# A change to a kernel

A Trainium2 kernel in raw Bass. Each change is traced through the code before it is run; then its result is given, and at the end why.

## The inputs

From the reference program:

~~~python
D_MODEL = 1024
BATCH = 1
SEQ = 1024
DEPTH = 2
N_A_LAYERS = DEPTH // 2
N_B_LAYERS = DEPTH - N_A_LAYERS
CONV_WIDTH = 31
N_HEADS = 8
HEAD_DIM = D_MODEL // N_HEADS // 2
V_DIM = 2 * HEAD_DIM
QK_WIDTH = N_HEADS * 2 * HEAD_DIM
V_WIDTH = N_HEADS * V_DIM
D_FF = -(-(8 * D_MODEL) // (3 * 256)) * 256
Q_BLOCK = 128
EPS = 1e-6
kernel_name = "yoco_conformer_diffattn_alibi"
_drawn_inputs = setup_inputs
def setup_inputs(seed: int = 0) -> dict:
    key = jax.random.key(seed)
    ks = iter(jax.random.split(key, 32))
    f32 = jnp.float32
    def nrm(shape, scale):
        return jax.random.normal(next(ks), shape, f32) * scale
    def gain(shape):
        return 1.0 + nrm(shape, 0.02)
    D = D_MODEL
    return {
        "x": nrm((BATCH, SEQ, D), 1.0),
        "conv_norm_g": gain((N_A_LAYERS, D)),
        "pw1_w": nrm((N_A_LAYERS, D, 2 * D), D ** -0.5),
        "pw1_b": nrm((N_A_LAYERS, 2 * D), 0.02),
        "dw_w": nrm((N_A_LAYERS, CONV_WIDTH, D), CONV_WIDTH ** -0.5),
        "dw_b": nrm((N_A_LAYERS, D), 0.02),
        "conv_ln_g": gain((N_A_LAYERS, D)),
        "conv_ln_b": nrm((N_A_LAYERS, D), 0.02),
        "pw2_w": nrm((N_A_LAYERS, D, D), D ** -0.5),
        "pw2_b": nrm((N_A_LAYERS, D), 0.02),
        "kv_norm_g": gain((D,)),
        "w_k": nrm((D, QK_WIDTH), D ** -0.5),
        "w_v": nrm((D, V_WIDTH), D ** -0.5),
        "attn_norm_g": gain((N_B_LAYERS, D)),
        "w_q": nrm((N_B_LAYERS, D, QK_WIDTH), D ** -0.5),
        "lambda_q1": nrm((N_B_LAYERS, HEAD_DIM), 0.1),
        "lambda_k1": nrm((N_B_LAYERS, HEAD_DIM), 0.1),
        "lambda_q2": nrm((N_B_LAYERS, HEAD_DIM), 0.1),
        "lambda_k2": nrm((N_B_LAYERS, HEAD_DIM), 0.1),
        "subln_g": gain((N_B_LAYERS, V_DIM)),
        "w_o": nrm((N_B_LAYERS, V_WIDTH, D), V_WIDTH ** -0.5),
        "ffn_norm_g": gain((DEPTH, D)),
        "ffn_w1": nrm((DEPTH, D, D_FF), D ** -0.5),
        "ffn_w3": nrm((DEPTH, D, D_FF), D ** -0.5),
        "ffn_w2": nrm((DEPTH, D_FF, D), D_FF ** -0.5),
        "final_norm_g": gain((D,)),
    }
def setup_inputs(seed=0):
    import zlib
    import numpy as np
    out = dict(_drawn_inputs(seed))
    spreads = {}
    factors = {'conv_norm_g': 3.462,
     'pw1_b': 2.898,
     'conv_ln_g': 2.968,
     'conv_ln_b': 3.198,
     'kv_norm_g': 4.477,
     'attn_norm_g': 6.401,
     'lambda_k2': 4.003,
     'subln_g': 6.205,
     'ffn_norm_g': 2.88,
     'final_norm_g': 2.812}
    for name, (base, spread) in spreads.items():
        noise = np.random.default_rng([zlib.crc32(name.encode()), seed]).standard_normal(out[name].shape)
        drawn = base * np.exp(spread * noise) if base else spread * noise
        out[name] = __import__('jax').numpy.asarray(drawn.astype(out[name].dtype))
    for name, factor in factors.items():
        out[name] = (out[name] * factor).astype(out[name].dtype)
    return out
~~~

## The kernel

This version passes the check below. Parts that the changes do not touch are left out, as marked.

~~~python
import math
from contextlib import ExitStack
from dataclasses import dataclass
import concourse.bass as bass
from concourse import mybir
F32 = mybir.dt.float32
F32R = mybir.dt.float32r
F16 = mybir.dt.float16
ALU = mybir.AluOpType
ACT = mybir.ActivationFunctionType
AX_X = mybir.AxisListType.X
P = 128
D = 1024
T = 1024
HT = 512
KC = D // P
TB = T // P
# ... lines 18 to 21 left out
HEADS = 8
# ... lines 23 to 29 left out
LA, LB = 0, 1
# ... lines 31 to 49 left out
        for g, size in enumerate(self.sizes):
# ... lines 51 to 79 left out
WO0 = ATT0 + 3 * HEADS
# ... lines 81 to 102 left out
def square(v, k, hf=0):
# ... lines 104 to 106 left out
def squares_added(v, k, hf=0):
# ... lines 108 to 114 left out
STEPS = 5
MEAN_LAG = 2
# ... lines 117 to 156 stand in the diff
        if key not in bank:
            bank[key] = idle.pop(0)
            before[key] = holder[bank[key]]
            holder[bank[key]] = key
        if step == steps - 1:
# ... lines 162 to 167 stand in the diff
                     ("pw2_b", KC), ("ffn_norm_g", 2 * KC), ("kv_norm_g", KC), ("attn_norm_g", KC),
                     ("final_norm_g", KC), ("subln_g", 1)):
    VECS[_name] = (sum(r for _, r in VECS.values()), _rows)
NVEC = sum(r for _, r in VECS.values())
DWR = CW * KC // 2
KB = 1024
X_AT = 0
S_AT = 32 * KB
G_AT = S_AT + 64 * KB
# ... lines 177 to 179 left out
R_AT = RSTD_AT + 4 * KB
SMALL_AT = R_AT + 18 * KB
UP = PAD + HT
def trunk(nc, a, out):
    with ExitStack() as ctx:
        base = -(-nc.sbuf_base // 64) * 64
        def at(name, shape, dt, offset):
            return nc.alloc_sbuf_tensor_at(name, shape, dt, offset=base + offset)
        def sem(name):
            return ctx.enter_context(nc.semaphore(name))
        xrow = at("xrow", [P, TB, D], F32, X_AT)
        xT = at("xT", [P, TB, KC, P], F32, X_AT)
        Sh = at("Sh", [P, 2, KC, HT], F32R, S_AT)
        Sl = at("Sl", [P, 2, KC, HT], F32R, S_AT + 32 * KB)
# ... lines 194 to 220 left out
        ATh = at("ATh", [P, TB, 2 * P], F32R, G_AT)
        ATl = at("ATl", [P, TB, 2 * P], F32R, G_AT + 8 * KB)
        Qh = at("Qh", [P, T], F32R, G_AT + 16 * KB)
        Ql = at("Ql", [P, T], F32R, G_AT + 20 * KB)
        Kh = at("Kh", [P, T], F32R, G_AT + 24 * KB)
# ... lines 226 to 233 stand in the diff
        rstd = at("rstd", [P, 2, HT], F32, RSTD_AT)
        vS = at("vS", [P, T], F32, R_AT)
        bias = at("bias", [P, T], F16, R_AT + 4 * KB)
        sc0 = at("sc0", [P, 2, T], F32, R_AT + 6 * KB)
        sc1 = at("sc1", [P, T], F32, R_AT + 14 * KB)
        qS = at("qS", [P, T], F32, W_AT + 16 * KB)
        kS = at("kS", [P, T], F32, W_AT + 20 * KB)
        oback = at("oback", [P, 2, KC, HT], F32, S_AT + 32 * KB)
        o_dram = nc.dram_tensor("o_dram", (HEADS, P, T), F32, kind="Internal").ap()
        ident = at("ident", [P, P], F32, SMALL_AT)
# ... lines 244 to 249 stand in the diff
        lsum = small[:, 4:6]
# ... lines 251 to 257 stand in the diff
        xrs = small[:, 28:36]
        ps = nc.alloc_psum_tensor("ps", [P, 8, HT], F32)
        def col(name, k=0):
# ... lines 261 to 266 stand in the diff
        vec_in = sem("vec_in")
# ... lines 268 to 281 left out
        w_hi = sem("w_hi")
        w_lo = sem("w_lo")
# ... lines 284 to 311 left out
        bias_ok = sem("bias_ok")
        pj_mm = sem("pj_mm")
        pj_ev = sem("pj_ev")
        qk_hi = sem("qk_hi")
        qk_lo = sem("qk_lo")
# ... lines 317 to 319 left out
        att_s = sem("att_s")
        a_ok = sem("a_ok")
        tr_mm = sem("tr_mm")
        tr_hi = sem("tr_hi")
# ... lines 324 to 335 stand in the diff
        wo_ev = sem("wo_ev")
# ... lines 337 to 344 left out
        def flat(ap):
# ... lines 346 to 352 stand in the diff
            return BANK["r", j] if ("r", j) in BANK else 2 + j % 4
# ... lines 354 to 356 left out
        def down_size(b):
            for f in (F0A, F0B, F1):
                if f.block0 <= b < f.block0 + f.blocks():
                    for g, what, c, at_b in f.order():
                        if at_b == b and what == "w2":
                            return f.sizes[g]
            if b >= TAIL:
                return TAIL_SIZE
            return HEADS - 1 if WO0 <= b < WO0 + KC else KC
# ... lines 366 to 375 left out
        def _(sp):
# ... lines 377 to 388 left out
            def load(b, src):
                if b >= 2:
                    sp.wait_ge(w_lo, b - 1)
                sp.dma_start(raw[b % 2][:, 0:src.shape[1], :], src).then_inc(raw_in[b % 2], 16)
            pw1 = a["pw1_w"][0].rearrange("(k p) n -> p k n", p=P)
            pw2 = a["pw2_w"][0].rearrange("(k p) n -> p k n", p=P)
            def cols(w, n):
                return w[:, :, n * P:(n + 1) * P]
# ... lines 397 to 429 left out
            wv = a["w_v"].rearrange("(k p) n -> p k n", p=P)
# ... lines 431 to 465 stand in the diff
                sp.wait_ge(y_ok, t + 1)
                sp.dma_start(out[0, t * P:(t + 1) * P, :], yout[:, t, :]).then_inc(stored, 16)
            sp.wait_ge(stored, 16 * TB)
        @block.gpsimd
        def _(pool):
            pool.memset(ident[:, :], 0.0).then_inc(consts, 1)
            pool.memset(ones[:, :], 1.0).then_inc(consts, 1)
            pool.memset(eps, EPS).then_inc(consts, 1)
# ... lines 474 to 513 left out
        def _(act):
# ... lines 515 to 534 left out
            def hi(b):
# ... lines 536 to 544 left out
                    act.wait_ge(mm, results_through(TAIL - RING + (b - TAIL) // 2))
# ... lines 546 to 552 stand in the diff
                act.wait_ge(x_in[t], 16)
                act.activation(flat(sq[:, :, :]), xrow[:, t, :], ACT.Square,
                               accum_out=xss[:, t:t + 1]).then_inc(xss_ok, 1)
                act.wait_ge(xss_ok, t + 1)
                act.activation(xrs[:, t:t + 1], xss[:, t:t + 1], ACT.Sqrt, bias=eps, scale=1.0 / D).then_inc(xsd_ok, 1)
# ... lines 558 to 674 left out
            for n in range(2, KC):
                att_square(LB, n, F0B)
            root(5, LB, SUM_ATT_B)
            def att_split(h, r):
# ... lines 679 to 703 stand in the diff
                act.activation(Kh[:, cs], kS[:, cs], ACT.Copy).then_inc(qk_hi, 1)
            def exps(t, c):
                w = (t % TB + 1) * P
                act.wait_ge(s_ev, 2 * t + c + 1)
                v = (sc1[:, 0:w] if c else sc0[:, t % 2, 0:w])
                m = 2 * (t % 2) + c
                act.activation(v, v, ACT.Exp, bias=negmax[:, m:m + 1], scale=-1.0,
                               accum_out=rowsum[:, m:m + 1]).then_inc(e_ok, 1)
            def v_split(h, n):
                key = "v", h, n
                act.wait_ge(tr_mm, SPLIT_TURN[key] + 1)
                act.activation(flat(Vh[:, 4 * n:4 * n + 4, :]), ps[:, BANK[key], :], ACT.Copy).then_inc(tr_hi, 1)
            def weights_split(h, i, n):
                key = "w", h, i, n
                j0 = 4 * n
                nj = min(4, i + 1 - j0)
                act.wait_ge(tr_mm, SPLIT_TURN[key] + 1)
# ... lines 721 to 801 stand in the diff
                for hf in F1.halves:
                    act.wait_ge(wo_ev, 4 * KC)
                    act.activation(by_block(Sh[:, hf, n, :]), X(n, hf), ACT.Copy,
                                   scale=col("ffn_norm_g", KC + n)).then_inc(s_hi, 1)
# ... lines 806 to 821 left out
        def _(dve):
# ... lines 823 to 1056 left out
            def att_lo(h, r):
                b = att_block(h, r)
# ... lines 1059 to 1075 stand in the diff
                    dve.scalar_tensor_tensor(qS[:, cs], ps[:, BANK["p", h, m], :], Q_SHIFT, rstd[:, m % 2, :],
                                             ALU.mult, ALU.mult).then_inc(pj_ev, 1)
                else:
                    dve.tensor_tensor((kS, vS)[m // 2 - 1][:, cs], ps[:, BANK["p", h, m], :], rstd[:, m % 2, :],
                                      ALU.mult).then_inc(pj_ev, 1)
            def qk_low(h, hf):
                cs = slice(hf * HT, (hf + 1) * HT)
                for n, (lo, hi, st) in enumerate(((Ql, Qh, qS), (Kl, Kh, kS))):
                    dve.wait_ge(qk_hi, 4 * h + 2 * hf + n + 1)
                    dve.tensor_tensor(lo[:, cs], st[:, cs], hi[:, cs].bitcast(F32), ALU.subtract).then_inc(qk_lo, 1)
            def score_rows(t, c):
                i = t % TB
                w = (i + 1) * P
                b0 = (TB - 1 - i) * P
                dve.wait_ge(s_mm, 2 * t + c + 1)
                if c and t:
                    dve.wait_ge(a_ok, t)
                m = 2 * (t % 2) + c
                dve.tensor_tensor_reduce(sc1[:, 0:w] if c else sc0[:, t % 2, 0:w],
                                         flat(ps[:, 2 + 2 * c:4 + 2 * c, :])[:, 0:w], bias[:, b0:b0 + w],
                                         -QK_SCALE / Q_SHIFT, 3e38, ALU.add, ALU.min, negmax[:, m:m + 1]).then_inc(s_ev, 1)
            def att_weights(t):
# ... lines 1098 to 1111 stand in the diff
                dve.tensor_tensor(flat(Vl[:, 4 * n:4 * n + 4, :]), ps[:, BANK[key], :],
                                  flat(Vh[:, 4 * n:4 * n + 4, :]).bitcast(F32), ALU.subtract).then_inc(tr_ev, 1)
            def weights_low(h, i, n):
                key = "w", h, i, n
                j0 = 4 * n
                nj = min(4, i + 1 - j0)
                qs = slice((i % 2) * P, (i % 2 + 1) * P)
                dve.wait_ge(tr_hi, SPLIT_TURN[key] + 1)
# ... lines 1120 to 1232 stand in the diff
                    lo(F1.block0)
                    lo(F1.block0 + 1)
# ... lines 1235 to 1268 left out
        def _(pe):
            def transpose(dst, src, m=P):
                return pe.transpose(dst, src, ident[0:m, 0:m])
# ... lines 1272 to 1283 left out
            def product(dst, lh, ll, rh, rl, start, stop):
                pe.matmul(dst, ll, rh, start=start, stop=False)
                pe.matmul(dst, lh, rl, start=False, stop=False)
                return pe.matmul(dst, lh, rh, start=False, stop=stop)
# ... lines 1288 to 1436 left out
            def bank_free(key):
                b = BEFORE[key]
# ... lines 1439 to 1447 stand in the diff
                    pe.wait_ge(tr_ev, SPLIT_TURN[b] + 1)
            def project(h, m, k0, k1, turn=None):
                slot, hf = SLOT[m // 2], m % 2
                key = "p", h, m
                if k0 == 0:
                    pe.wait_ge(w_lo, att_block(h, m // 2) + 1)
                    bank_free(key)
                for k in range(k0, k1):
                    if turn is not None:
                        pe.wait_ge(s_lo, (OP_ATT + hf) * KC + k + 1)
                    ins = product(ps[:, BANK[key], :], Wh[slot][:, k, :], Wl[slot][:, k, :], Sh[:, hf, k, :],
                                  Sl[:, hf, k, :], k == 0, k == KC - 1)
                if k1 == KC:
                    ins.then_inc(pj_mm, 1)
            def scores(t):
                h, i = t // TB, t % TB
                qs = slice(i * P, (i + 1) * P)
                if i in (0, 4):
                    pe.wait_ge(qk_lo, 4 * h + 2 + i // 2)
                for c in range(2):
# ... lines 1468 to 1470 left out
                    for n0 in range(0, (i + 1) * P, HT):
                        n1 = min((i + 1) * P, n0 + HT)
                        ins = product(ps[:, 2 + 2 * c + n0 // HT, 0:n1 - n0], Qh[cp, qs], Ql[cp, qs],
                                      Kh[cp, n0:n1], Kl[cp, n0:n1], True, True)
# ... lines 1475 to 1481 stand in the diff
                ins.then_inc(tr_mm, 1)
            def weights_turn(h, i, n):
                key = "w", h, i, n
                t = TB * h + i
                pe.wait_ge(a_ok, t + 1)
                bank_free(key)
                for j in range(4 * n, min(4 * n + 4, i + 1)):
# ... lines 1489 to 1514 stand in the diff
                elif j < 2 * KC and ("r", j - 4) in BANK:
                    pe.wait_ge(s_ev, 2 * HEADS * TB)
# ... lines 1517 to 1548 stand in the diff
                t = TB * h + i
# ... lines 1550 to 1590 stand in the diff
                if i == 1:
# ... lines 1592 to 1649 left out
~~~

## The check

Each version is built for the chip and then run in the instruction-level simulator with its race detector on. The run must end, and the outputs must be finite and agree with the reference within bounds. A version can fail by a data race, a semaphore race, a deadlock, NaN or inf, wrong values, a read of memory that it has not written, or a refusal by the build. The simulator fills memory that was never written with NaN and refuses most reads of bytes that still belong to an earlier tile.

## Change 1, to the kernel above

~~~diff
--- before.py
+++ after.py
@@ -117,40 +117,56 @@
 CENTRE_AT, SUM_AT, ROOT_AT, SCALE_AT, SPLIT_AT = 55, 56, 60, 61, 63
 ATT_SPLIT_AT, ATT_ROOT_AT = 4, 14
 UP_END = F0A.blocks() - KC
-FILL = [(2, 2, 2, 2), (2, 2, 1, 0), (2, 2, 2, 0), (2, 2, 1, 0), (1, 1, 2, 1), (2, 1, 2, 1), (1, 1, 2, 1), (1, 2, 2, 3)]
-LAST_FILL = [(2, 2, 2, 2), (0, 0, 0, 0), (0, 0, 2, 1), (0, 2, 1, 0), (3, 3, 3, 2), (3, 2, 3, 2), (2, 2, 3, 2),
-             (0, 3, 3, 4)]
-LAST_DONE = [sum(map(sum, LAST_FILL[1:i + 1])) // (HEADS - 1) for i in range(TB)]
-MORDER = (5, 0, 1, 2, 3, 4)
-def projection(h, u):
-    if h == HEADS - 1 and u >= KC:
-        return ("r", (u - KC) // (HEADS - 1)), (u - KC) % (HEADS - 1), HEADS - 1
-    return ("p", h + (u >= KC), MORDER[u // KC]), u % KC, KC
+FILL = [(2, 2, 2, 2), (2, 2, 1, 0), (2, 2, 2, 0), (2, 2, 1, 0), (1, 1, 2, 1), (2, 1, 2, 1), (2, 1, 1, 1), (4, 2, 1, 1)]
+LAST_FILL = [(2, 2, 2, 1), (2, 2, 2, 1), (2, 2, 2, 1), (2, 2, 2, 1), (3, 2, 2, 1), (3, 2, 2, 1), (3, 2, 2, 1),
+             (5, 2, 2, 2)]
+LAST = HEADS - 1
+ORDER = [(0, 2, 1, 3, 4, 5)] + [(0, 1, 2, 3, 4, 5)] * (HEADS - 2) + [(0, 2, 4, 1, 3, 5)]
+RESULTS = [(n, LA) for n in range(4)] + [(n, LB) for n in range(4)] + [(n, hf) for n in range(4, KC) for hf in (LA, LB)]
+STORED = HEADS - 2
+OPERAND_AT = {(LAST - 1, 5): ((0, LA), (1, LA)), (LAST - 1, 6): ((2, LA), (3, LA)),
+              (LAST - 1, 7): ((4, LA), (5, LA), (6, LA)), (LAST, 0): ((0, LB), (1, LB), (2, LB)),
+              (LAST, 1): ((3, LB), (4, LB), (5, LB)), (LAST, 2): ((6, LB),), (LAST, 7): ((7, LA),)}
+WO_AT = {(LAST - 1, 6): 0, (LAST - 1, 7): 1, (LAST, 1): 2, (LAST, 2): 3}
+def projected_through(h, m):
+    return 6 * h + ORDER[h].index(m) + 1
+def result_at(n, hf):
+    return RESULTS.index((n, hf))
+def fill_table(h):
+    return LAST_FILL if h == LAST else FILL
+def unit(h, u):
+    if h == LAST:
+        return ("r", u // LAST), u % LAST, LAST
+    return ("p", h + 1, ORDER[h + 1][u // KC]), u % KC, KC
+def units(h, i, part):
+    u0 = sum(map(sum, fill_table(h)[:i])) + sum(fill_table(h)[i][:part])
+    return range(u0, u0 + fill_table(h)[i][part])
+def results_through_row(i):
+    return range(sum(map(sum, LAST_FILL[:i + 1])) // LAST)
+def results_in(i):
+    return range(len(results_through_row(i - 1)) if i else 0, len(results_through_row(i)))
+OUT_UNITS = LAST * 2 * KC
+OUT_DONE = sum(map(sum, LAST_FILL))
+OPERAND_END = min(2 * KC, len(results_through_row(TB - 1)) + 2)
 def row_parts(h, i):
-    table = LAST_FILL if h == HEADS - 1 else FILL
-    u = sum(map(sum, table[:i]))
     for part in range(4):
         if part == 1:
-            if i == 5:
-                yield ("o", h, 0), 0, 1
             yield ("w", h, i, 0), 0, 1
         if part == 2 and i < 2:
             yield ("v", h, i), 0, 1
-        if part == 3:
-            if i == 0 and h:
-                yield ("o", h - 1, 1), 0, 1
-            if i >= 4:
-                yield ("w", h, i, 1), 0, 1
-        for n in range(table[i][part]):
-            yield projection(h, u)
-            u += 1
+        if part == 3 and i >= 4:
+            yield ("w", h, i, 1), 0, 1
+        for u in units(h, i, part):
+            yield unit(h, u)
+    for k, hf in OPERAND_AT.get((h, i), ()):
+        yield ("b", k, hf), 0, 1
 def through_banks():
-    for m in (0, 2, 1, 3, 4):
+    for m in ORDER[0]:
         yield ("p", 0, m), 0, 1
     for h in range(HEADS):
         for i in range(TB):
             yield from row_parts(h, i)
-    yield ("o", HEADS - 1, 1), 0, 1
+    yield ("b", LAST, LB), 0, 1
 def plan():
     bank, before, idle, holder = {}, {}, [0, 1, 6], {0: None, 1: None, 6: None}
     for key, step, steps in through_banks():
@@ -162,6 +178,7 @@
             idle.append(bank[key])
     return bank, before
 BANK, BEFORE = plan()
+OPERAND_TURN = {key[1:]: n for n, key in enumerate(k for k in BANK if k[0] == "b")}
 SPLIT_TURN = {key: n for n, key in enumerate(k for k in BANK if k[0] in "wv")}
 VECS = {}
 for _name, _rows in (("conv_norm_g", KC), ("pw1_b", 2 * KC), ("dw_b", KC), ("conv_ln_g", KC), ("conv_ln_b", KC),
@@ -226,8 +243,7 @@
         Kl = at("Kl", [P, T], F32R, G_AT + 28 * KB)
         Vh = at("Vh", [P, TB, P], F32R, G_AT + 32 * KB)
         Vl = at("Vl", [P, TB, P], F32R, G_AT + 36 * KB)
-        ob = at("ob", [P, HT], F32, G_AT + 40 * KB)
-        rb = at("rb", [P, HT], F32, G_AT + 42 * KB)
+        orow = [at(f"orow{r}", [P, TB, P], F32, G_AT + 40 * KB + r * 4 * KB) for r in range(2)]
         raw = [at(f"raw{r}", [P, KC, P], F32, RAW_AT + r * 4 * KB) for r in range(2)]
         Wh = [at(f"Wh{r}", [P, KC, P], F32R, W_AT + r * 8 * KB) for r in range(RING)]
         Wl = [at(f"Wl{r}", [P, KC, P], F32R, W_AT + r * 8 * KB + 4 * KB) for r in range(RING)]
@@ -244,6 +260,7 @@
         ones = at("ones", [P, P], F32, SMALL_AT + 512)
         vec = at("vec", [P, NVEC], F32, SMALL_AT + 1024)
         small = at("small", [P, 48], F32, SMALL_AT + 1024 + 416)
+        stats = at("stats", [P, 48], F32, SMALL_AT + 1024 + 416 + 192)
         eps = small[:, 0:1]
         neg_lam = small[:, 1:2]
         sub_g = small[:, 2:3]
@@ -251,7 +268,6 @@
         lexp = small[:, 6:8]
         negmax = small[:, 8:12]
         rowsum = small[:, 12:16]
-        rrow = small[:, 16:18]
         rlam = small[:, 18:19]
         xss = small[:, 20:28]
         yss = small[:, 36:44]
@@ -261,6 +277,10 @@
             return vec[:, bass.ds(VECS[name][0] + k, 1)]
         def X(k, hf):
             return xT[:, 4 * hf:4 * hf + 4, k, :]
+        def shares(h, i):
+            return stats[:, h % 2 * 2 * TB + 2 * i:h % 2 * 2 * TB + 2 * i + 2]
+        def oss(h, i0, i1):
+            return stats[:, 4 * TB + h % 2 * TB + i0:4 * TB + h % 2 * TB + i1]
         def by_block(ap):
             return ap.rearrange("p (a b) -> p a b", b=P)
         consts = sem("consts")
@@ -324,12 +344,12 @@
         tr_ev = sem("tr_ev")
         pv_mm = sem("pv_mm")
         osq_ok = sem("osq_ok")
-        ov_mm = sem("ov_mm")
         ostd_ok = sem("ostd_ok")
         orec_ok = sem("orec_ok")
         o_ev = sem("o_ev")
         o_out = sem("o_out")
-        o_in = [sem(f"o_in{k}") for k in range(HEADS - 1)]
+        o_in = [[sem(f"o_in{hf}_{k}") for k in range(STORED)] for hf in range(2)]
+        o_tr = sem("o_tr")
         o_hi = sem("o_hi")
         o_lo = sem("o_lo")
         wo_mm = sem("wo_mm")
@@ -346,7 +366,6 @@
             return ap.rearrange("p a b -> p (a b)")
         Q_R, K_R, V_R = range(3)
         SLOT = {Q_R: 0, K_R: 1, V_R: 3}
-        FIRST_ORDER = (0, 2, 1, 3)
         def att_block(h, r):
             return ATT0 + 3 * h + r
         def wo_bank(j):
@@ -431,35 +450,34 @@
             def att_load(h, r):
                 if h < HEADS:
                     load(att_block(h, r), (wq, wk, wv)[r][:, :, h * P:(h + 1) * P])
-            def store(h, hf):
-                sp.wait_ge(o_ev, 2 * h + hf + 1)
-                sp.dma_start(o_dram[h, :, hf * HT:(hf + 1) * HT], ob[:, :]).then_inc(o_out, 16)
+            def store(h):
+                sp.wait_ge(o_ev, h + 1)
+                sp.dma_start(o_dram[h], flat(orow[h % 2][:, :, :])).then_inc(o_out, 16)
+            def read_back(hf):
+                sp.wait_ge(pj_mm, projected_through(LAST, 4 + hf))
+                sp.wait_ge(o_out, 16 * STORED)
+                for k in range(STORED):
+                    sp.dma_start(oback[:, hf, k, :], o_dram[k, :, hf * HT:(hf + 1) * HT]).then_inc(o_in[hf][k], 16)
             wo = a["w_o"][0]
-            wo_heads = wo[0:(HEADS - 1) * P, :].rearrange("(k p) n -> p k n", p=P)
+            wo_heads = wo[0:LAST * P, :].rearrange("(k p) n -> p k n", p=P)
             for r in (Q_R, K_R, V_R):
                 att_load(0, r)
             att_load(1, Q_R)
             att_load(1, K_R)
             for h in range(HEADS):
                 att_load(h + 1, V_R)
-                if h == HEADS - 1:
+                if h == LAST - 1:
                     for n in range(2):
                         load(WO0 + n, cols(wo_heads, n))
-                if h:
-                    store(h - 1, 1)
-                if h == HEADS - 1:
-                    sp.wait_ge(pj_mm, 6 * HEADS)
-                    for k in range(HEADS - 1):
-                        sp.wait_ge(o_out, 32 * (k + 1))
-                        sp.dma_start(oback[:, :, k, :], o_dram[k].rearrange("p (a b) -> p a b", b=HT)) \
-                            .then_inc(o_in[k], 16)
-                    for n in range(2, KC):
-                        load(WO0 + n, cols(wo_heads, n))
-                    load(WO0 + KC, wo[(HEADS - 1) * P:HEADS * P, :].rearrange("p (k n) -> p k n", n=P))
-                else:
-                    att_load(h + 2, Q_R)
-                    att_load(h + 2, K_R)
-                    store(h, 0)
+                if 0 < h <= STORED:
+                    store(h - 1)
+                att_load(h + 2, Q_R)
+                att_load(h + 2, K_R)
+                if h >= LAST - 1:
+                    read_back(h - LAST + 1)
+            for n in range(2, KC):
+                load(WO0 + n, cols(wo_heads, n))
+            load(WO0 + KC, wo[LAST * P:HEADS * P, :].rearrange("p (k n) -> p k n", n=P))
             ffn(F1)
             tail()
             for t in range(TB):
@@ -546,7 +564,7 @@
                 elif b >= F1.block0 + RING or RING <= b < F1.block0:
                     act.wait_ge(mm, results_through(b - RING))
                 elif b >= F1.block0:
-                    act.wait_ge(*{0: (wo_mm, 2 * KC - 2), 1: (wo_mm, 2 * KC), 2: (qk_lo, 4 * HEADS), 3: (wo_mm, 4 * KC)}[s])
+                    act.wait_ge(wo_mm, result_at(KC - 4 + s, LB) + 1 if s else 4 * KC)
                 act.activation(flat(ring_hi(b)), flat(raw[b % 2][:, 0:n, :]), ACT.Copy).then_inc(w_hi, 1)
             act.wait_ge(consts, 4)
             for t in range(TB):
@@ -679,25 +697,26 @@
                 b = att_block(h, r)
                 act.wait_ge(raw_ok, b - ATT0 + 1)
                 if h:
-                    act.wait_ge(pj_mm, 3 if (h, r) == (1, Q_R) else 6 * h - 6 + 2 * r + 2)
+                    act.wait_ge(pj_mm, max(projected_through(h - 1, 2 * r + hf) for hf in range(2)))
                 else:
                     act.wait_ge(mm, results_through(ATT0 - 1))
                 act.activation(flat(Wh[SLOT[r]]), flat(raw[b % 2]), ACT.Copy).then_inc(w_hi, 1)
-            def wo_split(j):
-                if j > KC:
+            def wo_split(n):
+                if n > KC:
                     return
-                b = WO0 + j
+                b = WO0 + n
                 act.wait_ge(raw_in[b % 2], 16 * (b // 2 + 1))
-                if j == KC:
-                    act.wait_ge(pj_mm, 6 * HEADS)
-                    act.activation(flat(Wh[3]), flat(raw[b % 2]), ACT.Copy).then_inc(w_hi, 1)
-                    return
-                act.wait_ge(*((pj_mm, 6 * HEADS) if j < 2 else (wo_mm, 2 * j - 2)))
-                act.activation(flat(Wh[j % 2][:, 0:HEADS - 1, :]), flat(raw[b % 2][:, 0:HEADS - 1, :]),
-                               ACT.Copy).then_inc(w_hi, 1)
+                if n >= 4:
+                    act.wait_ge(wo_mm, result_at(n - 4, LB) + 1)
+                elif n == 2:
+                    act.wait_ge(qk_lo, 4 * HEADS)
+                else:
+                    act.wait_ge(pj_mm, projected_through(LAST, (1, 3, None, 5)[n]))
+                size = down_size(b)
+                act.activation(flat(Wh[n % 4][:, 0:size, :]), flat(raw[b % 2][:, 0:size, :]), ACT.Copy).then_inc(w_hi, 1)
             def split_qk(h, hf):
                 cs = slice(hf * HT, (hf + 1) * HT)
-                act.wait_ge(pj_ev, 6 * h + (4 if h == 0 or hf else 3))
+                act.wait_ge(pj_ev, max(projected_through(h, hf), projected_through(h, 2 + hf)))
                 if h:
                     act.wait_ge(s_mm, 2 * TB * h)
                 act.activation(Qh[:, cs], qS[:, cs], ACT.Copy).then_inc(qk_hi, 1)
@@ -721,81 +740,79 @@
                 act.activation(ATh[:, j0:j0 + nj, (i % 2) * P:(i % 2 + 1) * P],
                                ps[:, BANK[key], 0:nj * P].rearrange("p (j q) -> p j q", q=P),
                                ACT.Copy).then_inc(tr_hi, 1)
-            def out_square(h, hf):
-                act.wait_ge(pv_mm, 4 * h + 2 * hf + 2)
-                if h == HEADS - 1 and hf:
-                    act.wait_ge(o_lo, HEADS)
-                elif h or hf:
-                    act.wait_ge(o_out, 16 * (2 * h + hf))
-                act.activation(ob[:, :], ps[:, 7, :], ACT.Square).then_inc(osq_ok, 1)
-            def out_root(h, hf):
-                act.wait_ge(ov_mm, 2 * h + hf + 1)
-                act.activation(rb[:, :], ps[:, BANK["o", h, hf], :], ACT.Sqrt, bias=eps,
-                               scale=1.0 / P).then_inc(ostd_ok, 1)
-            def out_again(k):
-                act.wait_ge(o_in[k], 16)
-                act.activation(Sh[:, :, k, :], oback[:, :, k, :], ACT.Copy, scale=sub_g).then_inc(o_hi, 1)
-            def out_last(hf):
-                act.wait_ge(o_ev, 2 * HEADS - 1 + hf)
-                act.activation(Sh[:, hf, HEADS - 1, :], ob[:, :], ACT.Copy, scale=sub_g).then_inc(o_hi, 1)
+            def out_row(h, i):
+                t = TB * h + i
+                o = ps[:, 7, i % 4 * P:(i % 4 + 1) * P]
+                act.wait_ge(pv_mm, t + 1)
+                if i == 0 and h >= 2:
+                    act.wait_ge(o_out, 16 * (h - 1))
+                act.activation(orow[h % 2][:, i, :], o, ACT.Copy, scale=shares(h, i)[:, 0:1])
+                act.activation(o, o, ACT.Square, scale=shares(h, i)[:, 0:1],
+                               accum_out=oss(h, i, i + 1)).then_inc(osq_ok, 1)
+            def out_root(h, i0, i1):
+                act.wait_ge(osq_ok, TB * h + i1)
+                act.activation(oss(h, i0, i1), oss(h, i0, i1), ACT.Sqrt, bias=eps, scale=1.0 / P).then_inc(ostd_ok, 1)
+            def operand_high(k, hf):
+                act.wait_ge(o_tr, OPERAND_TURN[k, hf] + 1)
+                act.activation(Sh[:, hf, k, :], ps[:, BANK["b", k, hf], :], ACT.Copy, scale=sub_g).then_inc(o_hi, 1)
             def row(h, i):
-                t, last = TB * h + i, h == HEADS - 1
-                if i == 5:
-                    out_root(h, 0)
+                t, last = TB * h + i, h == LAST
                 weights_split(h, i, 0)
-                if i == 0 and h:
-                    out_square(h - 1, 1)
+                if i:
+                    out_row(h, i - 1)
+                elif h:
+                    out_row(h - 1, TB - 1)
                 if i < TB - 1:
                     exps(t + 1, 0)
-                if i == 4:
-                    out_square(h, 0)
-                if i < TB - 1:
                     exps(t + 1, 1)
                 elif not last:
                     split_qk(h + 1, 0)
                 if i < 2:
                     v_split(h, i)
-                if i == 0 and h:
-                    out_root(h - 1, 1)
                 if i >= 4:
                     weights_split(h, i, 1)
-                if not last:
-                    if i in (0, 2):
-                        att_split(h + 1, K_R + i // 2)
-                    if i == 5 and h < HEADS - 2:
-                        att_split(h + 2, Q_R)
-                    if i == TB - 1:
-                        split_qk(h + 1, 1)
-                        exps(t + 1, 0)
-                        exps(t + 1, 1)
-                else:
-                    if i == 0:
-                        wo_split(0)
-                        wo_split(1)
-                    if 1 <= i < 4:
-                        for k in range(3 * i - 3, min(3 * i, HEADS - 1)):
-                            out_again(k)
-                    if i == 6:
-                        out_last(0)
-                    if i:
-                        for j in range(LAST_DONE[i - 1] // 2, LAST_DONE[i] // 2):
-                            wo_split(j + 2)
+                if i == 0 and h:
+                    out_root(h - 1, 4 if h == LAST else 0, TB)
+                if i == 4 and h >= LAST - 1:
+                    out_root(h, 0, 4)
+                if h == 0 and i == 0:
+                    att_split(1, K_R)
+                if i == 1 and not last:
+                    att_split(h + 1, V_R)
+                if i in (5, 6) and h < LAST - 1:
+                    att_split(h + 2, Q_R + i - 5)
+                for k, hf in OPERAND_AT.get((h, i), ()):
+                    operand_high(k, hf)
+                if (h, i) in WO_AT:
+                    wo_split(WO_AT[h, i])
+                if last:
+                    for j in results_in(i):
+                        if RESULTS[j][1]:
+                            wo_split(RESULTS[j][0] + 4)
+                elif i == TB - 1:
+                    split_qk(h + 1, 1)
+                    exps(t + 1, 0)
+                    exps(t + 1, 1)
             att_split(0, V_R)
-            att_split(1, Q_R)
             split_qk(0, 0)
             split_qk(0, 1)
+            att_split(1, Q_R)
             exps(0, 0)
             exps(0, 1)
             for h in range(HEADS):
                 for i in range(TB):
                     row(h, i)
-            out_square(HEADS - 1, 1)
-            out_root(HEADS - 1, 1)
-            j0 = LAST_DONE[TB - 1] // 2
-            wo_split(j0 + 2)
-            out_last(1)
-            for j in range(j0 + 1, KC):
-                wo_split(j + 2)
+            out_row(LAST, TB - 1)
+            out_root(LAST, 4, TB)
+            operand_done = False
+            for j in range(len(results_through_row(TB - 1)), 2 * KC):
+                if j == OPERAND_END and not operand_done:
+                    operand_high(LAST, LB)
+                    operand_done = True
+                if RESULTS[j][1]:
+                    wo_split(RESULTS[j][0] + 4)
+            if not operand_done:
+                operand_high(LAST, LB)
             hi(F1.block0)
             hi(F1.block0 + 1)
             for n in range(KC):
@@ -1059,17 +1076,16 @@
                 dve.wait_ge(w_hi, b + 1)
                 dve.tensor_tensor(flat(Wl[SLOT[r]]), flat(raw[b % 2]), flat(Wh[SLOT[r]]).bitcast(F32),
                                   ALU.subtract).then_inc(w_lo, 1)
-            def wo_lo(j):
-                if j > KC:
+            def wo_lo(n):
+                if n > KC:
                     return
-                b = WO0 + j
-                s, n = (3, KC) if j == KC else (j % 2, HEADS - 1)
+                b, size = WO0 + n, down_size(WO0 + n)
                 dve.wait_ge(w_hi, b + 1)
-                dve.tensor_tensor(flat(Wl[s][:, 0:n, :]), flat(raw[b % 2][:, 0:n, :]),
-                                  flat(Wh[s][:, 0:n, :]).bitcast(F32), ALU.subtract).then_inc(w_lo, 1)
-            def projected(h, m, turn=None):
+                dve.tensor_tensor(flat(Wl[n % 4][:, 0:size, :]), flat(raw[b % 2][:, 0:size, :]),
+                                  flat(Wh[n % 4][:, 0:size, :]).bitcast(F32), ALU.subtract).then_inc(w_lo, 1)
+            def projected(h, m):
                 cs = slice(m % 2 * HT, (m % 2 + 1) * HT)
-                dve.wait_ge(pj_mm, 6 * h + (m if turn is None else turn) + 1)
+                dve.wait_ge(pj_mm, projected_through(h, m))
                 if m < 4 and h:
                     dve.wait_ge(qk_lo, 4 * h)
                 if m < 2:
@@ -1098,14 +1114,13 @@
                 w = (t % TB + 1) * P
                 p0 = sc0[:, t % 2, 0:w]
                 m = 2 * (t % 2)
+                rr = shares(t // TB, t % TB)
                 dve.wait_ge(e_ok, 2 * t + 2)
-                dve.reciprocal(rrow, rowsum[:, m:m + 2]).then_inc(att_s, 1)
-                dve.wait_ge(att_s, 3 * t + 1)
-                dve.tensor_tensor(rlam, rrow[:, 1:2], neg_lam, ALU.mult).then_inc(att_s, 1)
-                dve.wait_ge(att_s, 3 * t + 2)
-                dve.tensor_scalar(sc1[:, 0:w], sc1[:, 0:w], rlam, None, ALU.mult).then_inc(att_s, 1)
-                dve.wait_ge(att_s, 3 * t + 3)
-                dve.scalar_tensor_tensor(p0, p0, rrow[:, 0:1], sc1[:, 0:w], ALU.mult, ALU.add).then_inc(a_ok, 1)
+                dve.reciprocal(rr, rowsum[:, m:m + 2]).then_inc(att_s, 1)
+                dve.wait_ge(att_s, 2 * t + 1)
+                dve.tensor_scalar(rlam, rowsum[:, m:m + 1], rr[:, 1:2], neg_lam, ALU.mult, ALU.mult).then_inc(att_s, 1)
+                dve.wait_ge(att_s, 2 * t + 2)
+                dve.scalar_tensor_tensor(p0, sc1[:, 0:w], rlam, p0, ALU.mult, ALU.add).then_inc(a_ok, 1)
             def v_low(h, n):
                 key = "v", h, n
                 dve.wait_ge(tr_hi, SPLIT_TURN[key] + 1)
@@ -1120,113 +1135,99 @@
                 dve.tensor_tensor(ATl[:, j0:j0 + nj, qs],
                                   ps[:, BANK[key], 0:nj * P].rearrange("p (j q) -> p j q", q=P),
                                   ATh[:, j0:j0 + nj, qs].bitcast(F32), ALU.subtract).then_inc(tr_ev, 1)
-            def out_recip(h, hf, part):
-                v = rb[:, part * (HT // 2):(part + 1) * (HT // 2)]
-                dve.wait_ge(ostd_ok, 2 * h + hf + 1)
-                dve.reciprocal(v, v).then_inc(orec_ok, 1)
-            def out_norm(h, hf):
-                dve.wait_ge(orec_ok, 4 * h + 2 * hf + 2)
-                dve.tensor_tensor(ob[:, :], ps[:, 7, :], rb[:, :], ALU.mult).then_inc(o_ev, 1)
-            def out_again_low(k):
-                dve.wait_ge(o_hi, k + 1)
-                dve.scalar_tensor_tensor(Sl[:, :, k, :], oback[:, :, k, :], sub_g, Sh[:, :, k, :].bitcast(F32), ALU.mult, ALU.subtract).then_inc(o_lo, 1)
-            def out_last_low(hf):
-                k = HEADS - 1
-                dve.wait_ge(o_hi, k + hf + 1)
-                dve.scalar_tensor_tensor(Sl[:, hf, k, :], ob[:, :], sub_g, Sh[:, hf, k, :].bitcast(F32),
-                                         ALU.mult, ALU.subtract).then_inc(o_lo, 1)
+            def out_norm(h, i0, i1, turn):
+                o = orow[h % 2][:, i0:i1, :]
+                dve.wait_ge(ostd_ok, turn + 1)
+                dve.reciprocal(oss(h, i0, i1), oss(h, i0, i1)).then_inc(orec_ok, 1)
+                dve.wait_ge(orec_ok, turn + 1)
+                dve.tensor_tensor(o, o, oss(h, i0, i1).unsqueeze(2).to_broadcast([P, i1 - i0, P]),
+                                  ALU.mult).then_inc(o_ev, 1)
+            def operand_low_part(k, hf):
+                dve.wait_ge(o_hi, OPERAND_TURN[k, hf] + 1)
+                dve.scalar_tensor_tensor(Sl[:, hf, k, :], ps[:, BANK["b", k, hf], :], sub_g,
+                                         Sh[:, hf, k, :].bitcast(F32), ALU.mult, ALU.subtract).then_inc(o_lo, 1)
             def add_out(j):
-                hf, n = (j % 2, j // 2) if j < 2 * KC else (j // KC - 2, j % KC)
+                n, hf = RESULTS[j] if j < 2 * KC else (j % KC, j // KC - 2)
                 dve.wait_ge(wo_mm, j + 1)
                 if j >= 2 * KC:
-                    dve.wait_ge(wo_ev, 2 * n + hf + 1)
+                    dve.wait_ge(wo_ev, result_at(n, hf) + 1)
                 dve.tensor_tensor(X(n, hf), by_block(ps[:, wo_bank(j), :]), X(n, hf), ALU.add).then_inc(wo_ev, 1)
             def evacuate(h, i, part):
-                if h < HEADS - 1 or i == 0:
-                    u0 = sum(map(sum, FILL[:i])) + sum(FILL[i][:part])
-                    for q in range(u0 // KC, (u0 + FILL[i][part]) // KC):
-                        projected(h + (q > 0), MORDER[q])
-                else:
-                    u0 = sum(map(sum, LAST_FILL[1:i])) + sum(LAST_FILL[i][:part])
-                    for j in range(u0 // (HEADS - 1), (u0 + LAST_FILL[i][part]) // (HEADS - 1)):
-                        add_out(j)
+                for u in units(h, i, part):
+                    key, step, steps = unit(h, u)
+                    if step == steps - 1:
+                        if key[0] == "r":
+                            add_out(key[1])
+                        else:
+                            projected(key[1], key[2])
             def row(h, i):
-                t, last = TB * h + i, h == HEADS - 1
+                t, last = TB * h + i, h == LAST
                 att_weights(t)
                 if i < TB - 1:
                     score_rows(t + 1, 0)
                     score_rows(t + 1, 1)
-                if i == 1 and h:
-                    out_recip(h - 1, 1, 0)
-                    out_recip(h - 1, 1, 1)
-                    out_norm(h - 1, 1)
-                if i == 5:
-                    out_recip(h, 0, 0)
                 evacuate(h, i, 0)
                 weights_low(h, i, 0)
                 evacuate(h, i, 1)
                 if i < 2:
                     v_low(h, i)
-                if i == 5:
-                    out_recip(h, 0, 1)
-                    out_norm(h, 0)
                 if i == TB - 1 and not last:
                     qk_low(h + 1, 0)
                 evacuate(h, i, 2)
                 if i >= 4:
                     weights_low(h, i, 1)
-                if i == TB - 1 and not last:
+                evacuate(h, i, 3)
+                if i == 1 and h:
+                    out_norm(h - 1, 4 if last else 0, TB, h if last else h - 1)
+                if i == 5 and h >= LAST - 1:
+                    out_norm(h, 0, 4, h if h == LAST - 1 else h + 1)
+                if h == 0 and i == 0:
+                    att_lo(1, K_R)
+                if i == 1 and not last:
+                    att_lo(h + 1, V_R)
+                if i in (5, 6) and h < LAST - 1:
+                    att_lo(h + 2, Q_R + i - 5)
+                for k, hf in OPERAND_AT.get((h, i), ()):
+                    operand_low_part(k, hf)
+                if (h, i) in WO_AT:
+                    wo_lo(WO_AT[h, i])
+                if last:
+                    for j in results_in(i):
+                        if RESULTS[j][1]:
+                            wo_lo(RESULTS[j][0] + 4)
+                elif i == TB - 1:
                     qk_low(h + 1, 1)
-                evacuate(h, i, 3)
-                if not last:
-                    if i in (0, 2):
-                        att_lo(h + 1, K_R + i // 2)
-                    if i == 5 and h < HEADS - 2:
-                        att_lo(h + 2, Q_R)
-                    if i == TB - 1:
-                        dve.wait_ge(bias_ok, 2 * (h + 1) + 4)
-                        score_rows(t + 1, 0)
-                        score_rows(t + 1, 1)
-                else:
-                    if i == 0:
-                        wo_lo(0)
-                        wo_lo(1)
-                    if 1 <= i < 4:
-                        for k in range(3 * i - 3, min(3 * i, HEADS - 1)):
-                            out_again_low(k)
-                    if i == 6:
-                        out_last_low(0)
-                    if i:
-                        for j in range(LAST_DONE[i - 1], LAST_DONE[i]):
-                            if j % 2:
-                                wo_lo(j // 2 + 2)
-            for turn, m in enumerate(FIRST_ORDER):
+                    dve.wait_ge(bias_ok, 2 * (h + 1) + 4)
+                    score_rows(t + 1, 0)
+                    score_rows(t + 1, 1)
+            for turn, m in enumerate(ORDER[0][:4]):
                 if turn == 2:
                     recip(5, LB)
                     dve.wait_ge(rstd_ok, 6)
-                projected(0, m, turn)
-            att_lo(0, V_R)
-            att_lo(1, Q_R)
-            projected(0, 4)
+                    att_lo(0, V_R)
+                projected(0, m)
             qk_low(0, 0)
             qk_low(0, 1)
+            projected(0, 4)
+            att_lo(1, Q_R)
             dve.wait_ge(bias_ok, 4)
             score_rows(0, 0)
             score_rows(0, 1)
+            projected(0, 5)
             for h in range(HEADS):
                 for i in range(TB):
                     row(h, i)
-            j0 = LAST_DONE[TB - 1]
-            for j in range(j0, 2 * KC):
-                if j == j0 + 2:
-                    out_recip(HEADS - 1, 1, 0)
-                    out_recip(HEADS - 1, 1, 1)
-                    out_norm(HEADS - 1, 1)
-                if j == j0 + 3:
-                    out_last_low(1)
+            out_norm(LAST, 4, TB, LAST + 2)
+            operand_done = False
+            for j in range(len(results_through_row(TB - 1)), 2 * KC):
+                if j == OPERAND_END:
+                    operand_low_part(LAST, LB)
+                    operand_done = True
                 add_out(j)
-                if j % 2:
-                    wo_lo(j // 2 + 2)
+                if RESULTS[j][1]:
+                    wo_lo(RESULTS[j][0] + 4)
+            if not operand_done:
+                operand_low_part(LAST, LB)
             for j in range(2 * KC, 4 * KC):
                 add_out(j)
                 if j == 2 * KC + 1:
@@ -1439,9 +1440,9 @@
                 if b is None:
                     pe.wait_ge(add_ok, 6 * KC)
                 elif b[0] == "p":
-                    pe.wait_ge(pj_ev, 6 * b[1] + (FIRST_ORDER.index(b[2]) if b[1] == 0 and b[2] < 4 else b[2]) + 1)
-                elif b[0] == "o":
-                    pe.wait_ge(ostd_ok, 2 * b[1] + b[2] + 1)
+                    pe.wait_ge(pj_ev, projected_through(b[1], b[2]))
+                elif b[0] == "b":
+                    pe.wait_ge(o_lo, OPERAND_TURN[b[1:]] + 1)
                 elif b[0] == "r":
                     pe.wait_ge(wo_ev, b[1] + 1)
                 else:
@@ -1475,7 +1476,7 @@
                     ins.then_inc(s_mm, 1)
             def v_turn(h, n):
                 key = "v", h, n
-                pe.wait_ge(pj_ev, 6 * h + 5 + n)
+                pe.wait_ge(pj_ev, projected_through(h, 4 + n))
                 bank_free(key)
                 for j in range(4):
                     ins = transpose(ps[:, BANK[key], j * P:(j + 1) * P], vS[:, (4 * n + j) * P:(4 * n + j + 1) * P])
@@ -1489,26 +1490,29 @@
                     ins = transpose(ps[:, BANK[key], (j - 4 * n) * P:(j - 4 * n + 1) * P],
                                     sc0[:, t % 2, j * P:(j + 1) * P])
                 ins.then_inc(tr_mm, 1)
-            def values(h, pair):
-                i = 2 * pair + 1
-                q0 = pair % 2 * 2 * P
+            def values(h, i):
+                t = TB * h + i
+                qs = slice(i % 2 * P, (i % 2 + 1) * P)
                 pe.wait_ge(tr_ev, SPLIT_TURN["w", h, i, i // 4] + 1)
-                if pair == 0:
-                    pe.wait_ge(tr_ev, SPLIT_TURN["v", h, 0] + 1)
-                if pair == 2:
-                    pe.wait_ge(tr_ev, SPLIT_TURN["v", h, 1] + 1)
-                if pair % 2 == 0 and 2 * h + pair // 2:
-                    pe.wait_ge(o_ev, 2 * h + pair // 2)
+                if i in (0, 4):
+                    pe.wait_ge(tr_ev, SPLIT_TURN["v", h, i // 4] + 1)
+                if t >= 4:
+                    pe.wait_ge(osq_ok, t - 3)
                 for j in range(i + 1):
-                    c0 = P if j == i else 0
-                    ins = product(ps[:, 7, q0 + c0:q0 + 2 * P], Vh[:, j, :], Vl[:, j, :],
-                                  ATh[:, j, c0:2 * P], ATl[:, j, c0:2 * P], j == 0, j == i)
+                    ins = product(ps[:, 7, i % 4 * P:(i % 4 + 1) * P], ATh[:, j, qs], ATl[:, j, qs], Vh[:, j, :],
+                                  Vl[:, j, :], j == 0, j == i)
                 ins.then_inc(pv_mm, 1)
-            def out_sum(h, hf):
-                key = "o", h, hf
-                pe.wait_ge(osq_ok, 2 * h + hf + 1)
+            def operand_turn(k, hf):
+                key = "b", k, hf
+                if k < STORED:
+                    pe.wait_ge(o_in[hf][k], 16)
+                else:
+                    pe.wait_ge(o_ev, STORED + 2 * (k - STORED) + hf + 1)
                 bank_free(key)
-                pe.matmul(ps[:, BANK[key], :], ones[:, :], ob[:, :], start=True, stop=True).then_inc(ov_mm, 1)
+                for j in range(4):
+                    src = oback[:, hf, k, j * P:(j + 1) * P] if k < STORED else orow[k % 2][:, 4 * hf + j, :]
+                    ins = transpose(ps[:, BANK[key], j * P:(j + 1) * P], src)
+                ins.then_inc(o_tr, 1)
             def out_free(j):
                 if ("r", j) in BANK:
                     bank_free(("r", j))
@@ -1517,32 +1521,29 @@
                 else:
                     pe.wait_ge(wo_ev, j - 3)
             def out_product(u):
-                j, k = u // (HEADS - 1), u % (HEADS - 1)
-                n, hf = j // 2, j % 2
+                j, k = u // LAST, u % LAST
+                n, hf = RESULTS[j]
                 if k == 0:
                     pe.wait_ge(w_lo, WO0 + n + 1)
                     out_free(j)
-                if n == 0:
-                    pe.wait_ge(o_lo, k + 1)
-                ins = product(ps[:, wo_bank(j), :], Wh[n % 2][:, k, :], Wl[n % 2][:, k, :], Sh[:, hf, k, :],
-                              Sl[:, hf, k, :], k == 0, k == HEADS - 2)
-                if k == HEADS - 2:
+                pe.wait_ge(o_lo, OPERAND_TURN[k, hf] + 1)
+                ins = product(ps[:, wo_bank(j), :], Wh[n % 4][:, k, :], Wl[n % 4][:, k, :], Sh[:, hf, k, :],
+                              Sl[:, hf, k, :], k == 0, k == LAST - 1)
+                if k == LAST - 1:
                     ins.then_inc(wo_mm, 1)
             def out_last(j):
                 hf, n = j // KC - 2, j % KC
-                k = HEADS - 1
+                k = LAST
                 pe.wait_ge(w_lo, WO0 + KC + 1)
-                pe.wait_ge(o_lo, k + hf + 1)
+                pe.wait_ge(o_lo, OPERAND_TURN[k, hf] + 1)
                 out_free(j)
-                product(ps[:, wo_bank(j), :], Wh[3][:, n, :], Wl[3][:, n, :], Sh[:, hf, k, :], Sl[:, hf, k, :],
+                product(ps[:, wo_bank(j), :], Wh[0][:, n, :], Wl[0][:, n, :], Sh[:, hf, k, :], Sl[:, hf, k, :],
                         True, True).then_inc(wo_mm, 1)
             def fill(h, i, part):
-                table = LAST_FILL if h == HEADS - 1 else FILL
-                u0 = sum(map(sum, table[:i])) + sum(table[i][:part])
-                for u in range(u0, u0 + table[i][part]):
-                    key, k, _ = projection(h, u)
+                for u in units(h, i, part):
+                    key, k, _ = unit(h, u)
                     if key[0] == "r":
-                        out_product(u - KC)
+                        out_product(u)
                     else:
                         project(key[1], key[2], k, k + 1)
             def row(h, i):
@@ -1550,41 +1551,39 @@
                 if i < TB - 1:
                     scores(t + 1)
                 fill(h, i, 0)
-                if i == 0 and h:
-                    values(h - 1, 3)
-                if i in (2, 4, 6):
-                    values(h, i // 2 - 1)
-                if i == 5:
-                    out_sum(h, 0)
+                if i:
+                    values(h, i - 1)
+                elif h:
+                    values(h - 1, TB - 1)
                 weights_turn(h, i, 0)
                 fill(h, i, 1)
                 if i < 2:
                     v_turn(h, i)
                 fill(h, i, 2)
-                if i == 0 and h:
-                    out_sum(h - 1, 1)
                 if i >= 4:
                     weights_turn(h, i, 1)
                 fill(h, i, 3)
-                if i == TB - 1 and h < HEADS - 1:
+                for k, hf in OPERAND_AT.get((h, i), ()):
+                    operand_turn(k, hf)
+                if i == TB - 1 and h < LAST:
                     scores(t + 1)
-            for turn, m in enumerate(FIRST_ORDER):
+            for turn, m in enumerate(ORDER[0]):
                 if turn == 2:
                     sum_up(SUM_ATT_B)
-                project(0, m, 0, KC, turn)
-            project(0, 4, 0, KC)
-            scores(0)
+                project(0, m, 0, KC, turn if turn < 4 else None)
+                if turn == 4:
+                    scores(0)
             for h in range(HEADS):
                 for i in range(TB):
                     row(h, i)
-            last = (HEADS - 1) * 2 * KC
-            done = sum(map(sum, LAST_FILL[1:]))
-            for u in range(done, last):
-                if u == done + 3:
-                    values(HEADS - 1, 3)
-                if u == done + 7:
-                    out_sum(HEADS - 1, 1)
+            for u in range(OUT_DONE, OUT_UNITS):
+                if u == OUT_DONE + 3:
+                    values(LAST, TB - 1)
+                if u == OPERAND_END * LAST:
+                    operand_turn(LAST, LB)
                 out_product(u)
+            if OPERAND_END == 2 * KC:
+                operand_turn(LAST, LB)
             for j in range(2 * KC, 4 * KC):
                 out_last(j)
             def beside_f1(i):
~~~

### Trace

1. Hunks in order.
- Tables: `FILL`, `LAST_FILL`, `ORDER`, `RESULTS`, `OPERAND_AT`, `WO_AT`. The bank plan for banks 0, 1, 6 now has "b" keys and no "o" keys.
- `ob`/`rb` become `orow[0..1]` at G_AT+40 and +44 KB. `stats` is added (48 fp32), and `rrow` goes.
- `ov_mm` goes. `o_in` becomes 2x6 semaphores, and `o_tr` is new.
- SP: one store per head, and read-back by half.
- ACT/DVE/PE: output rows are now [query, dv] in quarters of bank 7, RMS per row, transposed operands, and W_o through four slots.

2. Space. `stats` starts at SMALL_AT+1632 and ends at +1824. Its columns are `shares` 0..31 and `oss` 32..47, so it fits its own 48. `vec` needs 97 columns (388 B) of 416. RAW_AT's definition is left out, so neither the total nor `orow[1]` against `raw` can be formed; nothing printed contradicts a 48 KB G region.

3. Counts. `FILL` rows sum to 8,5,6,5,5,6,5,8 = 48 = 6*8, so each head projects exactly the next. `LAST_FILL` gives 7,7,7,7,8,8,8,11 = 63 = 9*7. Thus results 0..8 sit in banks 0/1/6, `OPERAND_END` = 11, `OUT_UNITS` = 112.

4. Bank plan against PE order. The plan yields part 0, w0, part 1, v, part 2, w1, part 3, then "b". PE `row` does the same. The prologue has six "p" keys in `ORDER[0]`; (0,3) reuses bank 0 after `pj_ev` 1, (0,4) bank 1 after 2, (0,5) bank 6 after 3. DVE evacuates 0,2,1,3, then 4, then 5 after `score_rows(0)`. PE issues `scores(0)` before project 5, so no cycle forms.

5. Head-to-head weights. Splits run 1K (0,0), 1V (0,1), 2Q (0,5), 2K (0,6), up to 7V (6,1), in block order. At (h,5), Q waits for projections 0,1 of h+1, unit 16 of 35. At (h,6), K waits for unit 32, reached by row 5. For the last head, V starts at unit 16, in row 2 of head 6, after the split in row 1. This closes.

6. Can oback overwrite live Sl? `read_back(0)` waits for `projected_through(7, 4)` = 45. `ORDER[7]` is (0,2,4,1,3,5), so all LA projections are done by 45. `read_back(1)` waits for 48. Later `Sl[:, hf, k, :]` overwrites oback[k] only after `o_tr`, then `o_hi`. This closes.

7. Values. `values(h,i)` takes lhsT = ATh[j, qs] and rhs = Vh[j], giving [query, dv]. ATh parity i%2 is rewritten only after `weights_turn(h,i)`, which PE issues after `values(h,i-1)`; MATMULs complete in program order. Vh is rewritten after `v_turn(h,0)`, behind `values(h-1,7)`. The weights lack 1/r0: p0 + sc1*(r0*neg_lam/r1). ACT multiplies by `shares[...,0:1]` = 1/r0, restoring the old value. `att_s` is now two per t, with waits 2t+1 and 2t+2. This agrees.

8. Norm. `ostd_ok` counts 1..6 for heads 0..5, 7 at (6,4), 8 at (7,0), 9 at (7,4), 10 at the end. `out_norm` turns 0..5, 6 at (6,5), 7 at (7,1), 8 at (7,5), and LAST+2 = 9 match. `o_ev` runs in step; operand (6,LA) waits 7, (6,LB) 8, (7,LA) 9, (7,LB) 10. All match.

9. Reuse of orow. `out_row(h,0)` waits for `o_out` 16*(h-1), meaning stores 0..h-2. Could store h-1 fill that count? Its `out_norm` follows DVE `v_low(h,1)`, which needs ACT `v_split(h,1)`, behind that very wait. It cannot. Transposing each 128x128 block of the read-back gives [dv, query], where `sub_g` is per partition; this is right.

10. W_o slots. Blocks 0,1,3 follow the last Q, K, V projections. Block 2 lies on qS/kS and waits for `qk_lo` 32. Blocks 4..7 are split in rows 4..7 after results 4..7. Block 8 waits for `wo_mm` 10 and uses slot 0. LB operands of heads 0 to 6 are finished by row 2, before result 4 starts at unit 28 in row 4.

11. Is there a cycle at F1? ACT slot 0 now waits for `wo_mm` 32, while DVE does `lo(F1.block0)` and the next one after j = 17. If either used slot 0, it would hang. In the old code slot 3 carried the 4*KC wait and passed, so neither is slot 3. The 24 attention blocks and 9 W_o blocks put F1.block0 one slot after ATT0's. With 32 convolution blocks and FFN groups of 44 + 8g blocks, that is slot 1, then 2. The slot expression is left out, but this count fits the old table. Waits 12 and 14 are then satisfiable.

12. Tail. PE does `values(7,7)` at unit 66, result 10 without needing `wo_ev`, then the operand turn at unit 77. DVE's `out_norm` meanwhile needs only `pv_mm` 64 through ACT. Results 9..12 wait for `s_ev` 128, result 13 for `wo_ev` 10, after the operand. ACT's `wo_split(8)` needs result 9 only. No cycle.

13. Bank 7. ACT reads and rewrites quarter (i-1)%4 while PE may write quarter i%4: `pe.wait_ge(osq_ok, t - 3)` protects only the same quarter. Is the neighbour ordered? For i = 2, `values` waits for `tr_ev` of w(h,2,0), whose ACT split comes just before `out_row(h,1)`; no printed wait closes that. The bytes are disjoint, but the Trainium skill's PSUM page says different addresses in one bank and quadrant still collide if simultaneous. In time, ACT does `out_row` straight after the split, two 128-element operations. PE meanwhile does four units of three 512-column matmuls, `scores`, and two more units before `values(h,2)`. Overlap is unlikely, though not excluded by semaphore. From i = 4, the wait for w(h,i,1) orders it.

14. `out_row` issues a read of `o`, then an in-place Square, with only the second incrementing. The Trainium skill describes ScalarE as strict FIFO, so the second's increment covers the first too; the second does not read the first's output, but it overwrites what the first reads, and no wait stands between them. `start=True` on another quarter clears bits, not data, and each quarter's group ends before the next begins.

15. Weighing: semaphore counts, plan order, aliases and algebra close. The riskiest new access is the bank-7 sharing of step 13; same-quarter reuse is closed by `osq_ok, t - 3`, and the neighbouring quarter only by timing for small i. A detector demanding bank-level order would report that first. The unseen G bound is second. The forecast is a pass, with a bank conflict as the main alternative.

Verdict before the run: it passes the check (chance of passing: 68 in 100).

### Result

The version failed with a data race.

~~~text
PsumBankConflict: PSUM bank conflict (core 0): PE WRITE(ps) and the earlier Activation WRITE(ps) both use PSUM bank 7, partitions 0-31, and nothing orders them: the earlier instruction is Activation instruction #467 and engine PE is only synchronized with Activation instructions through #465.
Prior Instruction I-2038 : ACT Activation out=[dt.float32@ps_set+3584:[[4096, 128], [1, 128]], dt.float32@stats_124_set+32:[[48, 128], [1, 1]]] in=[dt.float32@ps_set+3584:[[4096, 128], [1, 128]], 0, dt.float32@stats_124_set:[[48, 128], [1, 1]], 0] func=ActivationFunctionType.Square  update:S[osq_ok]++1
Current Instruction I-13072 :  PE Matmult wait:S[tr_ev]>=3 out=[dt.float32@ps_set+3712:[[4096, 128], [1, 128]]] in=[dt.float32r@Vh_98_set:[[1024, 128], [1, 128]], dt.float32r@ATl_93_set+128:[[2048, 128], [1, 128]]] start_tensor_calc=True stop_tensor_calc=False tile_size=(128, 128) tile_position=(0, 0) 
~~~

## Trying a fix

Step 13 found it: ACT #467 is the Square of `out_row(0, 0)` at `ps`+3584, and the PE write at +3712 is `values(0, 1)`. `tr_ev` 3 synchronizes PE only through #465, and `t - 3` guards only the quarter. Bank 7 needs `osq_ok` at `t`.

~~~diff
--- before.py
+++ after.py
@@ -1497,6 +1497,6 @@
                 if i in (0, 4):
                     pe.wait_ge(tr_ev, SPLIT_TURN["v", h, i // 4] + 1)
-                if t >= 4:
-                    pe.wait_ge(osq_ok, t - 3)
+                if t:
+                    pe.wait_ge(osq_ok, t)
                 for j in range(i + 1):
                     ins = product(ps[:, 7, i % 4 * P:(i % 4 + 1) * P], ATh[:, j, qs], ATl[:, j, qs], Vh[:, j, :],
~~~

Count `t` means that `out_row` has finished every earlier row, so PE and ACT take turns on bank 7. No cycle forms: ACT reaches `out_row(h, i - 1)` in row i, needing only PE's row i, while `values(h, i)` stands in row i + 1; in the tail, count 63 comes from ACT's row (7, 7). The main risks left are hidden later faults: the unseen bound of `orow[1]` and the F1 slot waits of step 11. Chance of passing: 77 in 100.

The patched version passed the check.

The pass confirms that `pe.wait_ge(osq_ok, t)` closes the bank 7 conflict and that no second fault trips the check; the patched version was not run on a chip. It cures the fault by a real order and gives up PE filling one quarter while ACT drains another. The forecast's "needing only PE's row i" is false: from head 2 on, `out_row(h, 0)` also waits for `o_out`.

## Why change 1 failed

The deciding rule is in the message and the Trainium skill's PSUM page: guard by bank and quadrant, not address. By that page an overlap on a chip raises `PSUM_COLLISION` and a colliding ScalarE write is mostly dropped. Whether the timings would really overlap is not run.

Before the change, bank 7 was read only after both pairs of a half, and the next half's `values` waited for `o_ev`.

The trace in hindsight. Step 13 found the hazard and then dismissed it. It wrote "no printed wait closes that" and cited the bank rule, yet judged that "Overlap is unlikely", and step 15 kept the pass. That put a timing guess where an ordering was needed, although the check runs a race detector, which asks for an order.

Step 13 took i = 2 as its example; the first exposed case is i = 1 of head 0. By the printed waits (three lines of `scores` are left out), rows 1, 2 and 3 of heads 0 to 6 are exposed, and row 3 of the last head; that head's rows 1 and 2 are ordered by waits PE makes earlier, for v(7,1) in `operand_turn(4, LB)` and for W_o block 3 in `out_product`. Row 0 is covered by the v(h,0) wait and rows 4 to 7 by the w(h,i,1) wait, since ACT issues both splits after `out_row`; step 13 was right about the latter. The patched version states the order for all rows in one wait.

Step 15 was right that the wait closes same-quarter reuse. The recounts of `FILL`, `LAST_FILL` and `NVEC` in steps 2 and 3 hold.

To carry over. When a change splits one PSUM bank into slots that PE fills while ACT or DVE drains others, every write by PE and every access by the other engine to that bank and quadrant must be ordered, in one direction or the other, whichever slots they touch. An unordered pair found there decides the forecast, however far apart the timings seem.
